# A change to a kernel

A Trainium2 kernel in Tile. Each change is traced through the code before it is run; then its result is given, and at the end why.

## The inputs

From the reference program:

~~~python
D_MODEL = 1024
BATCH = 1
SEQ = 512
DEPTH = 1
D_MIX = D_MODEL
DIFF_WIDTH = D_MIX // 2
DIFF_HEADS = 4
DIFF_QK_DIM = 64
DIFF_V_DIM = DIFF_WIDTH // DIFF_HEADS
NSA_WIDTH = D_MIX - DIFF_WIDTH
NSA_HEADS = 8
NSA_HEAD_DIM = NSA_WIDTH // NSA_HEADS
NSA_KV_HEADS = 2
NSA_GROUP = NSA_HEADS // NSA_KV_HEADS
CMP_BLOCK = 32
CMP_STRIDE = 16
CMP_HIDDEN = 256
SEL_BLOCK = 64
SEL_TOPK = 8
N_LOCAL_BLOCKS = 2
FORCE_BONUS = 1000.0
WINDOW = 512
Q_BLOCK = 128
SEL_Q_BLOCK = 32
RMS_EPS = 1e-6
NEG_BIG = -1e30
COL_DIFF_Q = DIFF_HEADS * 2 * DIFF_QK_DIM
COL_DIFF_K = DIFF_HEADS * 2 * DIFF_QK_DIM
COL_DIFF_V = DIFF_WIDTH
COL_DIFF_Z = DIFF_WIDTH
COL_NSA_Q = NSA_WIDTH
COL_NSA_KV = 6 * NSA_KV_HEADS * NSA_HEAD_DIM
COL_NSA_Z = NSA_WIDTH
COL_NSA_GATE = 3 * NSA_HEADS
IN_COLS = COL_DIFF_Q + COL_DIFF_K + COL_DIFF_V + COL_DIFF_Z + COL_NSA_Q + COL_NSA_KV + COL_NSA_Z + COL_NSA_GATE
D_CONV = 512
CONV_K = 3
N_HEADS = 8
HEAD_DIM = 64
D_ATTN = N_HEADS * HEAD_DIM
N_IDX_HEADS = 8
def setup_inputs(seed=0):
    out = dict(first_inputs(seed))
    for name, value in second_inputs(seed + 1).items():
        if name != "x":
            out[name + "_2"] = value
    return out
def setup_inputs(seed=0):
    import zlib
    import numpy as np
    out = dict(_drawn_inputs(seed))
    spreads = {}
    factors = {'norm_g': 2.673,
     'diff_q_norm_g': 4.71,
     'diff_k_norm_g': 5.756,
     'diff_lambda_q1': 34.09,
     'diff_lambda_k2': 3.112,
     'diff_subln_g': 4.824,
     'nsa_q_norm_g': 8.0,
     'nsa_k_norm_g': 8.0,
     'cmp_pos': 3.667,
     'cmp_b1': 8.0,
     'g_mix_2': 2.696,
     'b_gate_2': 8.0,
     'g_ffn_2': 11.792,
     'g_final_2': 7.745,
     'rel_bias_2': 3.434}
    for name, (base, spread) in spreads.items():
        noise = np.random.default_rng([zlib.crc32(name.encode()), seed]).standard_normal(out[name].shape)
        drawn = base * np.exp(spread * noise) if base else spread * noise
        out[name] = __import__('jax').numpy.asarray(drawn.astype(out[name].dtype))
    for name, factor in factors.items():
        out[name] = (out[name] * factor).astype(out[name].dtype)
    return out
~~~

## The kernel

This version passes the check below. Parts that the changes do not touch are left out, as marked.

~~~python
import contextlib
import heapq
import math
import concourse.bass as bass
import concourse.tile as tile
from concourse import mybir
from concourse.masks import make_identity
F32 = mybir.dt.float32
F32R = mybir.dt.float32r
AF = mybir.ActivationFunctionType
OP = mybir.AluOpType
AX = mybir.AxisListType.X
P = 128
T = 512
NT = 4
D = 1024
EPS = 1e-6
NEG = -1e30
TAKEN = -3e38
D_FF = 2816
LAG1, LAG2, DEPTH, AHEAD = 12000, 4000, 8, 2
LAG = {"hid": 6000, "qr": 7500, "kr": 4000, "q": 6000, "k": 11000, "nk": 9500, "i": 6500, "h": 8000, "pc": 7500, "od": 4000, "or": 3000}
FILL = {"b": 900, "c0": 1200, "c1": 2800, "d0": 2000, "d1": 2000, "d2": 500, "d3": 100, "i": 1100, "n0": 1000, "n1": 600, "n2": 1000, "n3": 5100, "t": 1900}
WAHEAD, LOADS, DNS = 3, 6, 4000.0
RAWS = 2
KF = ("11", "21")
SEQ = "d0 d1 n0 n1 n2 d2 d3 n3"
DRAIN = True
CMPAT = 1
ORDER = "dk0 dQ0 kvc dv0 nQ0:01 nkv0:01 dz nkv1 nz nQ1 dQ1 dk1 dv1"
POOL = {"s": 3, "d": 0, "n": 1, "i": 2, "t": 3, "b": 1, "f": 1}
WARM = 24
XP = 2
SPLITS = 3000
BOTH = 0
TAIL = {"d": 1, "n": 0, "b": 2, "c": 0}
BUFS = {"k8": 13, "k4": 13, "kf": 3, "k2": 19, "kh": 4, "sm": 28}
def span(i):
    return (i + 1) * P
class Kernel:
# ... lines 41 to 52 left out
        self.after = None
# ... lines 54 to 64 left out
    def t(self, cls, shape, dt=F32, name="w"):
        return self.pool.tile(shape, dt, name=name, tag=cls, bufs=BUFS[cls])
    def const(self, shape, name, dt=F32):
        return self.pool.tile(shape, dt, name=name, tag="c_" + name, bufs=1)
    def ps(self, shape, dt=F32, name="ps"):
        return self.psum.tile(shape, dt, name=name, tag="ps", bufs=8)
    def spend(self, ns):
        self.clock += ns
        if self.busy:
            return
        self.busy = True
        while self.pending and self.pending[0][0] <= self.clock:
            fn = heapq.heappop(self.pending)[3]
            fn()
        self.busy = False
    def advance(self):
        self.spend(max(0.0, self.pending[0][0] - self.clock))
    def defer(self, ns, fn, tag=None):
        heapq.heappush(self.pending, (self.clock + ns, self.serial, tag, fn))
        self.serial += 1
    def flush(self, tag=None):
        was, self.busy = self.busy, True
        while True:
            due = [e for e in self.pending if tag is None or e[2] == tag]
            if not due:
                break
            e = min(due, key=lambda e: e[:2])
            self.pending.remove(e)
            heapq.heapify(self.pending)
            e[3]()
        self.busy = was
    def drain(self, tag=None):
        while any(tag is None or e[2] == tag for e in self.pending):
            if not self.step():
                self.advance()
    def dense(self, tag, gen):
        self.queue.append((tag, gen, self.after))
    def step(self):
        while self.queue:
            tag, gen, after = self.queue[0]
            if after is not None and after not in self.done:
                return False
            try:
                next(gen)
                return True
            except StopIteration:
                self.queue.pop(0)
                self.done.add(tag)
        return False
    def later(self, fn, keep):
        self.tails.append(fn)
        while len(self.tails) > keep:
            self.tails.pop(0)()
        return fn
    def settle(self, fn=None):
        while self.tails if fn is None else fn in self.tails:
            self.tails.pop(0)()
    def fill(self, ns):
        self.credit = min(self.credit + ns, ns + 1300)
        while self.credit > 0 and self.queue:
            self.filling = True
            went = self.step()
            self.filling = False
            if not went:
                break
    def ensure(self, *tags):
        for tag in tags:
            while tag not in self.done:
                assert self.step() or tag in self.done, tag
            self.drain(tag) if DRAIN else self.flush(tag)
    def mm(self, out, lhsT, rhs, start, stop):
        self.nc.tensor.matmul(out, lhsT, rhs, start=start, stop=stop, skip_group_check=True)
        n = 1
        for s in rhs.shape[1:]:
            n *= s
        four = rhs.dtype == F32
        self.cost = getattr(self, "cost", 0.0) + (max(n * 1.68, 214.0) if four else max(n, 256) * 0.42)
    def mm3(self, out, a, b, start, stop):
        (ah, al), (bh, bl) = a, b
        self.mm(out, ah, bh, start, False)
        self.mm(out, ah, bl, False, False)
        self.mm(out, al, bh, False, stop)
    def tr(self, out, in_, ident):
        self.nc.tensor.transpose(out, in_, ident)
        self.cost = getattr(self, "cost", 0.0) + (56.0 if in_.dtype == F32R else 109.0)
    def tick(self):
        c, self.cost = getattr(self, "cost", 0.0), 0.0
        if self.filling and not self.busy:
            self.credit -= c
        self.spend(c)
    def unit(self, srcs, nk, n, cls="k4", ns=5160.0):
        self.units.append((srcs, nk, n, cls, ns))
    def _load(self):
        srcs, nk, n, cls, _ = self.units[self.loaded]
        raw = self.t(cls, [P, nk, n], F32, "raw")
        for c0, ap in srcs:
            self.nc.sync.dma_start(raw[:, :, c0:c0 + ap.shape[-1]], ap)
        self.raws[self.loaded] = raw
        self.loaded += 1
    def _split(self):
        _, nk, n, cls, _ = self.units[self.split]
        raw = self.raws.pop(self.split)
        hi = self.t(cls, [P, nk, n], F32R, "whi")
        lo = self.t(cls, [P, nk, n], F32R, "wlo")
        self.nc.scalar.copy(hi, raw)
        every = POOL[self.phase]
        (self.nc.gpsimd if every and self.split and self.split % every == 0 else self.nc.vector).tensor_tensor(
            lo, raw, hi.bitcast(F32), op=OP.subtract)
        self.parts[self.split] = (hi, lo)
        self.split += 1
    def prefetch(self, ahead):
        while self.loaded < min(max(self.taken, self.split) + ahead, len(self.units)):
            self._load()
    def take(self):
        j = self.taken
        self.taken += 1
        self.prefetch(RAWS)
        while self.split < len(self.units) and (
                self.split <= j or sum(u[4] for u in self.units[j + 1:self.split]) < SPLITS):
            if self.split >= self.loaded:
# ... lines 185 to 190 left out
def krows(w, k0, nk, c0, n):
    return w[k0 * P:(k0 + nk) * P, c0:c0 + n].rearrange("(k p) n -> p k n", p=P)
def parts_of(total, step):
    out, k = [], 0
    while k < total:
        out.append((k, min(step, total - k)))
        k += step
    return out
def buckets():
    import numpy as np
    n = np.arange(512)
    large = 16 + (np.log(np.maximum(n, 1).astype(np.float32) / np.float32(16))
                  / np.float32(math.log(128 / 16)) * np.float32(16)).astype(np.int32)
    return np.where(n < 16, n, np.minimum(large, 31))
def build(tc, pool, psum, dram, h):
    nc = tc.nc
    K = Kernel(tc, pool, psum, dram, h)
    t, ps, defer, tick = K.t, K.ps, K.defer, K.tick
    V, A, G = nc.vector, nc.scalar, nc.gpsimd
# ... lines 210 to 217 left out
        def __missing__(self, name):
            self[name] = MAKE[name]()
            return self[name]
    S, MAKE = Lazy(), {}
    def copy(eng, o, i):
        if eng is A:
            A.copy(o, i)
        else:
            eng.tensor_copy(o, i)
    def sm(n=8, name="s"):
        return t("sm", [P, n], F32, name)
    def f32(ap):
        return ap.bitcast(F32)
    def bcast(ap, n):
        return bass.AP(tensor=ap.tensor, offset=ap.offset, ap=[[0, P]] + list(ap.ap))
    def gen_ii(tag, lhs, w, cols, n, parts, evac, packed=True, wr=None, beside=(), cls="k4", ns=5160.0):
        for k0, nk in parts:
# ... lines 235 to 239 left out
            for piece in beside:
                piece.load()
        per = 2 if packed else 1
        def gen():
            banks = None
            for pi, (k0, nk) in enumerate(parts):
# ... lines 246 to 249 left out
                for tt in range(NT):
                    a, bank = tt % per, banks[tt // per]
                    for k in range(nk):
                        K.mm3(bank[:, a, :], lhs(k0 + k, tt), (wh[:, k, :], wl[:, k, :]),
                              pi == 0 and k == 0 and a == 0, last and k == nk - 1)
                    if last and a == per - 1:
                        evac(tt - a, per, bank)
                    tick()
# ... lines 258 to 262 left out
    def gen_i(tag, rhs, w, tiles, evac, nk=8, base=0):
# ... lines 264 to 268 left out
        def gen():
            for grp in groups:
                wh, wl = K.take()
                for gi, m in enumerate(grp):
                    o = ps([P, T], name="acc")
                    for k in range(nk):
                        a = (wh[:, k, gi * P:(gi + 1) * P], wl[:, k, gi * P:(gi + 1) * P])
                        K.mm3(o, a, rhs(k), k == 0, k == nk - 1)
                        if k % 2 and k < nk - 1:
                            tick()
                            yield
# ... lines 280 to 303 left out
    def rms_rows(halves, gB, both=False):
        ss, r = sm(2), sm(1)
        xn = [t("k2", [P, T], F32, "xn") for _ in range(2)]
        for c, a in enumerate(halves):
            junk = t("k2", [P, T], F32, "junk")
            A.activation(junk, a, AF.Square, scale=1.0 / 32.0, accum_out=ss[:, c:c + 1])
        if both:
            (G if both == 2 else V).tensor_tensor(xn[1], halves[1], gB[:, T:], op=OP.mult)
        G.tensor_scalar(r, ss[:, 0:1], ss[:, 1:2], EPS, op0=OP.add, op1=OP.add)
        G.tensor_tensor(r, r, mhalf, op=OP.pow)
        V.scalar_tensor_tensor(xn[0], halves[0], r, gB[:, :T], op0=OP.mult, op1=OP.mult)
        if both:
            A.activation(xn[1], xn[1], AF.Copy, scale=r)
        else:
            V.scalar_tensor_tensor(xn[1], halves[1], r, gB[:, T:], op0=OP.mult, op1=OP.mult)
        return xn
    def new_hT():
        return [[t("k8", [P, 4, T], F32R, "hT") for _ in range(2)] for _ in range(2)]
    def put_hT(xn, tt, hT):
        for b in range(2):
            pt = ps([P, 4, P], name="pt")
            for k in range(4):
                K.tr(pt[:, k, :], xn[b][:, k * P:(k + 1) * P], identF)
            s = slice(tt * P, (tt + 1) * P)
            A.copy(hT[0][b][:, :, s], pt)
            V.tensor_sub(hT[1][b][:, :, s], pt, f32(hT[0][b][:, :, s]))
        tick()
    def lhs_of(name):
        def f(k, tt):
            a = S[name]
            if K.pending:
                K.flush((name, tt))
            s = slice(tt * P, (tt + 1) * P)
            return a[0][k // 4][:, k % 4, s], a[1][k // 4][:, k % 4, s]
        return f
    def rhs_of(name):
        def f(k):
            a = S[name]
            for tt in range(NT if K.pending else 0):
                K.flush((name, tt))
            return a[0][k // 4][:, k % 4, :], a[1][k // 4][:, k % 4, :]
        return f
    xin = [t("kf" if tt < 3 else "k4", [P, D], F32, "xt") for tt in range(NT)]
    gB1 = t("k4", [P, D], F32, "gB")
    def x_load(tt):
        for c in range(XP):
            a = slice(c * D // XP, (c + 1) * D // XP)
            (nc.scalar if tt == 1 else nc.sync).dma_start(xin[tt][:, a], x[tt * P:(tt + 1) * P, a])
# ... lines 352 to 366 left out
    NV = 65
    maskc = K.const([P, T], "maskc")
    DM = K.const([P, T], "DM")
# ... lines 370 to 374 left out
    rel_rows = dram.tile([8, 640], F32, name="rel_rows")
    rel_all = dram.tile([8, P, 640], F32, name="rel_all")
    vec = K.const([P, NV], "vec")
    GD = K.const([P, 64], "GD")
    GN = K.const([P, 3, 64], "GN")
# ... lines 380 to 394 left out
        for c, nm in enumerate(("q1", "k1", "q2", "k2")):
# ... lines 396 to 405 left out
        V.tensor_scalar(maskc, dist, 0.0, NEG, op0=OP.is_gt, op1=OP.mult)
# ... lines 407 to 409 left out
        V.tensor_scalar(cmask, cmask, 0.0, NEG, op0=OP.is_gt, op1=OP.mult)
        V.tensor_scalar(rowok, rowok, 31.0, None, op0=OP.is_ge)
# ... lines 412 to 423 left out
    def relative_rows():
# ... lines 425 to 429 left out
        while a < 512:
            b = a
            while b < 512 and bk[b] == bk[a]:
                b += 1
            G.tensor_copy(rel[:, 512 - b:512 - a], rbT[:, int(bk[a]):int(bk[a]) + 1].to_broadcast([8, b - a]))
# ... lines 435 to 438 left out
    def head_rms(view, n):
        sq = t("k2", [P, n, 64], F32, "sq")
        A.activation(sq, view, AF.Square, scale=0.125)
        ss = sm(8)
        V.tensor_reduce(ss[:, :n], sq, axis=AX, op=OP.add)
        V.tensor_scalar(ss[:, :n], ss[:, :n], EPS, None, op0=OP.add)
        r = sm(8)
        G.tensor_tensor(r[:, :n], ss[:, :n], mhalf.to_broadcast([P, n]), op=OP.pow)
        return r
    def cls(n):
        return "k4" if n > 4 else "k2"
    def pair_split(src, n):
        q = t(cls(n), [P, n, 2, 64], F32R, "qs")
        A.copy(q[:, :, 0, :], src)
        V.tensor_sub(q[:, :, 1, :], src, f32(q[:, :, 0, :]))
        return q
    def dup_split(kn, n):
        kh = t(cls(n), [P, n, 2, 64], F32R, "kh")
        kl = t(cls(n), [P, n, 2, 64], F32R, "kl")
        b = kn[:, :, None, :].to_broadcast([P, n, 2, 64])
        A.copy(kh, b)
        V.tensor_sub(kl, b, f32(kh))
        return kh, kl
    def heads_T(src, n, t0, put, wait, tag):
        def go():
            for a in range(n):
                for eng, dst, srcs in put(a):
                    pt = ps([P, len(srcs), P], F32R, name="pt")
                    for c, s in enumerate(srcs):
                        K.tr(pt[:, c, :], s.rearrange("p l d -> p (l d)"), identR)
                    copy(eng, dst[:, :, (t0 + a) * P:(t0 + a + 1) * P], f32(pt))
            tick()
        defer(wait, go, tag)
    def q_evac(dst, qrow, extra=None):
        def evac(t0, n, bank):
            view = bank[:, :, 0:256].rearrange("p a (c d) -> p a c d", d=64)
            view = view[:, 0] if n == 1 else bank.rearrange("p a (c d) -> p (a c) d", d=64)
            m = 4 * n
            if extra is not None:
                extra(t0, bank)
            r = head_rms(view, m)
            def go():
                V.tensor_mul(r[:, :m], r[:, :m], qsc[:, qrow, 0:n].rearrange("p a c -> p (a c)"))
                qn = t("k2", [P, m, 64], F32, "qn")
                V.tensor_tensor(qn, view, r[:, :m, None].to_broadcast([P, m, 64]), op=OP.mult)
                qs = pair_split(qn, m)
                heads_T(qs, n, t0, lambda a: [(A, S[dst], [qs[:, 4 * a + c] for c in range(4)])], LAG["q"], dst)
            defer(LAG["qr"], go, dst)
        return evac
    def dk_evac(u):
        def evac(t0, n, bank):
            view = bank.rearrange("p a (c d) -> p (a c) d", d=64)
            r = head_rms(view, 8)
            R = t("k2", [P, 8, 64], F32, "R")
            G.tensor_tensor(R, GD[:, None, :].to_broadcast([P, 8, 64]), r[:, :, None].to_broadcast([P, 8, 64]),
                            op=OP.mult)
            def go():
                kn = t("k2", [P, 8, 64], F32, "kn")
                V.tensor_tensor(kn, view, R, op=OP.mult)
                kh, kl = dup_split(kn, 8)
                heads_T(None, n, t0, lambda a: [(A, S["dKd%d" % u], [kh[:, 4 * a + c] for c in range(4)]),
                                                (V, S["dKl%d" % u], [kl[:, 4 * a + c] for c in range(4)])],
                        LAG["k"], "dk%d" % u)
            defer(LAG["kr"], go, "dk%d" % u)
        return evac
    def dv_evac(u):
        def evac(t0, n, bank):
            d = S["dV%d" % u]
            A.copy(d[:, 0, t0:t0 + 2, :], bank)
            V.tensor_sub(d[:, 1, t0:t0 + 2, :], bank, f32(d[:, 0, t0:t0 + 2, :]))
        return evac
    def ng_evac(tt, bank):
        ex = sm(24)
        A.activation(ex, bank[:, 0, 256:280], AF.Exp, scale=-1.0)
        V.tensor_scalar(ex, ex, 1.0, None, op0=OP.add)
        V.reciprocal(gates[:, tt, :], ex)
    def softmax_rows(sc, bias, scale, n, z):
        p = t("k2", [P, T], F32, "p")
        nm = sm(1)
        V.tensor_tensor_reduce(out=p[:, :n], in0=sc[:, :n], in1=bias, scale=-scale, scalar=3e38,
                               op0=OP.add, op1=OP.min, accum_out=nm)
        S["exp"] = A.activation(p[:, :n], p[:, :n], AF.Exp, scale=-1.0, bias=nm, accum_out=z).ins
        return p
    def new_PT():
        return ([t("k4", [P, 2, T], F32R, "PTa") for _ in range(2)],
                [t("k2", [P, 2, 256], F32R, "PTb") for _ in range(2)])
    def probs_T(p, i, PT):
        pt = ps([P, i + 1, P], name="pt")
        for kt in range(i + 1):
            K.tr(pt[:, kt, :], p[:, kt * P:(kt + 1) * P], identF)
        m = min(i + 1, 2)
        pieces = [(pt[:, 0:m], [a[:, 0:m, i * P:(i + 1) * P] for a in PT[0]])]
        if i >= 2:
            pieces.append((pt[:, 2:i + 1], [a[:, 0:i - 1, (i - 2) * P:(i - 1) * P] for a in PT[1]]))
        for src, (dh, dl) in pieces:
            A.copy(dh, src)
            V.tensor_sub(dl, src, f32(dh))
        tick()
    def pv(o, PT, vals, first, last):
        for kt in range(NT):
            b = [a[:, kt, kt * P:] for a in PT[0]] if kt < 2 else [a[:, kt - 2, (kt - 2) * P:] for a in PT[1]]
            K.mm3(o[:, kt * P:], vals(kt), b, first and kt == 0, last and kt == NT - 1)
        tick()
    def pv_pair(o, PT, vals, first, last):
        for kt in range(NT):
            v = vals(kt)
            for c in range(2):
                b = PT[0][c][:, kt, kt * P:] if kt < 2 else PT[1][c][:, kt - 2, (kt - 2) * P:]
                K.mm(o[:, kt * P:], v, b, first and kt == 0 and c == 0, last and kt == NT - 1 and c == 1)
        tick()
    def fold(dst, o):
        low = t("k2", [P, T], F32, "low")
        A.copy(low[0:64], o[64:P])
        V.tensor_tensor(dst, o[0:64], low[0:64], op=OP.add)
    def scores(q, kd, kl, n):
        sc = ps([P, n], name="sc")
        K.mm(sc, q, kd[:, :n], True, False)
        K.mm(sc, q, kl[:, :n], False, True)
        return sc
    flight = [0]
    def enter():
        while flight[0] >= DEPTH:
            K.advance()
        flight[0] += 1
    def silu(name):
        if name + "s" not in S:
            z = S[name + "s"] = S[name]
            A.activation(z, z, AF.Silu)
            if name == "dz":
                for hd in range(4):
                    G.tensor_scalar(z[:, hd, :], z[:, hd, :], vec[:, 28:29], 0.8, op0=OP.mult, op1=OP.mult)
        return S[name]
    held, spread_heads = [], [0]
    def diff_head(hd, fill):
# ... lines 573 to 575 left out
        def finish():
            if "dv%d" % u not in K.done:
                return defer(1000, finish, "diff")
            o = ps([P, T], name="o")
# ... lines 580 to 585 left out
            def sums():
# ... lines 587 to 593 left out
                def spread():
                    if "dz" not in K.done:
                        return defer(1000, spread, "diff")
                    rb = ps([P, 4, P], name="pt")
# ... lines 598 to 603 left out
                    spread_heads[0] += 1
                    while held and spread_heads[0] > 2:
                        oTd_split(held.pop())
                    tick()
# ... lines 608 to 619 left out
            def tail(z=z, pp=pp, n=n):
                rz = sm(2)
                V.reciprocal(rz, z)
                V.tensor_mul(rz, rz, c01)
                G.tensor_scalar(pp[1][:, :n], pp[1][:, :n], rz[:, 1:2], 1.0, op0=OP.mult, op1=OP.mult)
                V.scalar_tensor_tensor(pp[0][:, :n], pp[0][:, :n], rz[:, 0:1], pp[1][:, :n], op0=OP.mult, op1=OP.add)
            K.later(tail, TAIL["d"])
            def go(i=i, p=pp[0], tail=tail):
                K.settle(tail)
                flight[0] -= 1
                if i == 0:
                    st["PT"] = new_PT()
                probs_T(p, i, st["PT"])
                if i == NT - 1:
                    defer(LAG2, finish, "diff")
# ... lines 635 to 641 left out
        for nm in ("dQ%d", "dKd%d", "dKl%d", "nQ%d", "nK%d"):
            MAKE[nm % u] = lambda: t("k8", [P, 4, T], F32R, "qk")
        MAKE["dV%d" % u] = lambda: t("k8", [P, 2, 4, 256], F32R, "dV")
    for nm in ("dz", "nz"):
        MAKE[nm] = lambda: t("k8", [P, 4, T], F32, "z")
    def z_evac(name, m0):
        def evac(m, o):
            A.copy(S[name][:, m - m0, :], o)
        return evac
    def nv_make():
        return t("k4", [P, 2, 4, P], F32R, "nV")
    def nkv_evac(g):
        MAKE["nV%d" % g] = nv_make
        def evac(t0, n, bank):
            kv = bank.rearrange("p a (b v d) -> p (a b) v d", v=2, d=64)
            r = head_rms(kv[:, :, 0, :], 4)
            R = t("k2", [P, 2, 2, 64], F32, "R")
# ... lines 659 to 665 left out
            def go():
                kn = t("k2", [P, 4, 64], F32, "kn")
                V.tensor_tensor(kn, kv[:, :, 0, :], R.rearrange("p a b d -> p (a b) d"), op=OP.mult)
                kh, kl = dup_split(kn, 4)
                heads_T(None, n, t0, lambda a: [(A, S["nK%d" % g], [kh[:, 2 * a], kh[:, 2 * a + 1],
                                                                   kl[:, 2 * a], kl[:, 2 * a + 1]])],
                        LAG["nk"], "nkv%d" % g)
            defer(LAG["kr"], go, "nkv%d" % g)
        return evac
    KC = K.const([P, 64], "KC")
# ... lines 676 to 698 left out
    class Compress:
        def __init__(self, v):
            self.v, self.loaded, self.k0 = v, 0, 0
        def load(self):
            if self.loaded < 16:
                K.unit([(0, krows(cw1[self.v], self.loaded, 4, 0, 256))], 4, 256, ns=860.0)
                self.loaded += 4
        def step(self):
# ... lines 707 to 719 left out
            if self.k0 == 16:
                H = t("k2", [P, 256], F32, "H")
# ... lines 722 to 738 left out
    def cmp_finish():
        for v in range(2):
# ... lines 741 to 757 left out
                def go(kd=kd):
                    pk = ps([P, 64], name="pt")
                    K.tr(pk, kd[0:64].rearrange("p a d -> p (a d)"), identF[0:64, 0:64])
                    A.copy(KC, pk)
                    tick()
                defer(2500, go, "kc")
            else:
# ... lines 765 to 771 left out
                def split():
                    VB = t("k4", [P, 8, P], F32R, "VB")
                    A.copy(VB[:, :, 0:64], VBf)
                    V.tensor_sub(VB[:, :, 64:P], VBf, f32(VB[:, :, 0:64]))
                    S["VB"] = VB
                defer(5000, split, "vb")
            tick()
    def cmp_attention(g):
        st = {}
        def rows(tt):
# ... lines 782 to 794 left out
            def tail():
                V.reciprocal(z, z)
                V.tensor_mul(z, z, gates[:, tt, 4 * g:4 * g + 4])
                if tt == 0:
                    V.tensor_scalar(z, z, rowok, None, op0=OP.mult)
                G.tensor_tensor(s, s, z[:, :, None].to_broadcast([P, 4, 32]), op=OP.mult)
            K.later(tail, TAIL["c"])
            def go():
                K.settle(tail)
                if tt == 0:
                    st["pc"] = ps([P, 4, P], name="pt")
                K.tr(st["pc"][:, tt, :], s.rearrange("p a c -> p (a c)"), identF)
                if tt == NT - 1:
                    PC = [t("k2", [P, T], F32R, "PC") for _ in range(2)]
                    pc = st["pc"].rearrange("p a b -> p (a b)")
                    A.copy(PC[0], pc)
                    V.tensor_sub(PC[1], pc, f32(PC[0]))
                    S["PC%d" % g] = PC
                tick()
# ... lines 814 to 816 left out
    def nsa_pair(j, fill, beside=None):
        g = j // 2
        st = {}
        def finish(item):
# ... lines 821 to 826 left out
            def close():
                second = "og" in st
                if "rows%d" % g not in K.done or second and "nz" not in K.done:
                    return defer(1000, close, "nsa")
                K.flush("pc%d" % g)
# ... lines 832 to 834 left out
                tick()
                if not second:
                    st["og"] = t("k2", [P, T], F32, "og")
                og = st["og"]
# ... lines 839 to 845 left out
        for item in range(4):
            if beside is not None and item == CMPAT:
                beside()
            hd, br = 2 * j + item // 2, item % 2
# ... lines 850 to 857 left out
                def tail(z=z, p=p, n=n, i=i, hd=hd, br=br):
                    V.reciprocal(z, z)
                    G.tensor_scalar(p[:, :n], p[:, :n], z, gates[:, i, 8 * (br + 1) + hd:8 * (br + 1) + hd + 1],
                                    op0=OP.mult, op1=OP.mult)
                K.later(tail, TAIL["n"])
                def go(i=i, p=p, item=item, tail=tail):
                    K.settle(tail)
                    flight[0] -= 1
                    if i == 0:
                        st[item] = new_PT()
                    probs_T(p, i, st[item])
                    if i == NT - 1:
                        defer(LAG2, lambda item=item: finish(item), "nsa")
# ... lines 871 to 875 left out
    def oTd_split(hd):
        a = S["oTd"]
        A.copy(a[0][:, hd, :], S["dz"][:, hd, :])
        V.tensor_sub(a[1][:, hd, :], S["dz"][:, hd, :], f32(a[0][:, hd, :]))
    def X_load(src):
        a = [t("k8", [P, NT, T], F32, "X") for _ in range(2)]
        for c in range(2):
            nc.sync.dma_start(a[c], src[:, c * T:(c + 1) * T].rearrange("(a p) n -> p a n", p=P))
        return a
    x1d = dram.tile([T, D], F32, name="x1d")
    MAKE["X"] = lambda: X_load(x)
    def X_store(tt, halves):
        for c in range(2):
            nc.sync.dma_start(x1d[tt * P:(tt + 1) * P, c * T:(c + 1) * T], halves[c])
        if tt == NT - 1:
            S.pop("X")
            MAKE["X"] = lambda: X_load(x1d)
    def pair_lhs(name):
        def f(k, tt):
            s = slice(tt * P, (tt + 1) * P)
            return S[name][0][:, k, s], S[name][1][:, k, s]
        return f
    def add_X(c0):
        def evac(t0, n, bank):
            xs = S["X"][c0 // T][:, t0:t0 + n, c0 % T:c0 % T + 256]
            V.tensor_tensor(xs, bank, xs, op=OP.add)
        return evac
    def add_rows(tt, banks):
        halves = []
        for c in range(2):
            xs = S["X"][c][:, tt, :]
            V.tensor_tensor(xs, banks[c], xs, op=OP.add)
            halves.append(xs)
        return halves
    def gain(name):
        g = t("k4", [P, D], F32, "gB")
        nc.sync.dma_start(g, bcast(h[name][0] if name != "g_final_2" else h[name], D))
        return g
    for nm in ("g_mix_2", "g_ffn_2", "g_final_2"):
        MAKE[nm] = lambda nm=nm: gain(nm)
    def next_norm(gname, tag, store=None):
        def evac(tt, banks):
            halves = add_rows(tt, banks)
            if store is not None:
                store(tt, halves)
            xn = rms_rows(halves, S[gname])
            defer(LAG["h"], lambda: put_hT(xn, tt, S[tag]), (tag, tt))
        return evac
# ... lines 924 to 940 left out
    for nm in ORDER.split():
        nm, _, b = nm.partition(":")
# ... lines 943 to 946 left out
    K.after, nm, k0 = ends[early]
    for c0 in range(0, D, 256):
        gen_ii("%s%d" % (nm, c0), pair_lhs(nm), w_out, [(c0, 256)], 256, [(0, 4)], add_X(c0), wr=k0)
    K.after, nm, k0 = ends[final]
# ... lines 951 to 955 left out
        for nm in ("iQ%d", "bQ%d"):
            MAKE[nm % u] = lambda: t("k8", [P, 4, T], F32R, "qk")
    for nm in ("iK", "bK"):
        MAKE[nm] = lambda: t("k4", [P, 2, T], F32R, "bK")
    def bv_make():
        return t("k2", [P, 4, P], F32R, "bV")
    MAKE["bV"] = bv_make
    def i_evac(u):
        def evac(tt, n, bank):
            qs = pair_split(bank[:, 0, 0:256].rearrange("p (c d) -> p c d", d=64), 4)
            heads_T(None, 1, tt, lambda a: [(A, S["iQ%d" % u], [qs[:, c] for c in range(4)])], LAG["i"], "idx")
            if u == 0:
                kh, kl = dup_split(bank[:, :, 256:320], 1)
                heads_T(None, 1, tt, lambda a: [(V, S["iK"], [kh[:, 0], kl[:, 0]])], LAG["i"], "idx")
            else:
                A.activation(iws[:, tt, :], bank[:, 0, 256:264], AF.Copy, scale=8 ** -0.5 * 64 ** -0.5)
        return evac
    def bq_evac(u):
        def evac(tt, n, bank):
            src = bank[:, 0, 0:256].rearrange("p (c d) -> p c d", d=64)
            qs = t("k2", [P, 4, 2, 64], F32R, "qs")
            A.activation(qs[:, :, 0, :], src, AF.Copy, scale=0.125)
            V.scalar_tensor_tensor(qs[:, :, 1, :], src, 0.125, f32(qs[:, :, 0, :]), op0=OP.mult, op1=OP.subtract)
            heads_T(None, 1, tt, lambda a: [(A, S["bQ%d" % u], [qs[:, c] for c in range(4)])], LAG["i"], "bq")
            if u == 0:
                kh, kl = dup_split(bank[:, :, 256:320], 1)
                heads_T(None, 1, tt, lambda a: [(V, S["bK"], [kh[:, 0], kl[:, 0]])], LAG["i"], "bq")
            else:
                v = S["bV"]
                A.copy(v[:, tt, 0:64], bank[:, 0, 256:320])
                V.tensor_sub(v[:, tt, 64:P], bank[:, 0, 256:320], f32(v[:, tt, 0:64]))
        return evac
    MAKE["yc"] = lambda: [t("k8", [P, 4, T], F32R, "yc") for _ in range(2)]
    for c in range(4):
        MAKE["sg%d" % c] = lambda: t("k8", [P, 4, T], F32, "sg")
    def conv_evac(m, o):
        kind, c = m // 4, m % 4
        if kind == 1:
            S["cc"] = t("k2", [P, T], F32, "cc")
            A.copy(S["cc"], o)
        elif kind == 2:
            u = t("k2", [P, T], F32, "cu")
            V.tensor_tensor(u, o, S["cc"], op=OP.mult)
            y = t("k2", [P, T], F32, "cy")
            w = [vec[:, 16 + 4 * k + c:17 + 4 * k + c] for k in range(3)]
            A.activation(y, u, AF.Copy, scale=w[2])
            V.scalar_tensor_tensor(y[:, 1:], u[:, :T - 1], w[1], y[:, 1:], op0=OP.mult, op1=OP.add)
            V.scalar_tensor_tensor(y[:, 2:], u[:, :T - 2], w[0], y[:, 2:], op0=OP.mult, op1=OP.add)
            S["cy"] = y
        else:
            y = S["cy"]
            V.tensor_tensor(y, o, y, op=OP.mult)
            yh, yl = [a[:, c, :] for a in S["yc"]]
            A.copy(yh, y)
            V.tensor_sub(yl, y, f32(yh))
    def gate_evac(m, o):
        sg = S["sg%d" % (m // 4)][:, m % 4, :]
        if m < 8:
            S["sig"] = A.activation(sg, o, AF.Sigmoid, bias=vec[:, m:m + 1]).ins
        else:
            A.copy(sg, o)
    def ya_evac(m, o):
        sg = S["sg%d" % (m // 4)][:, m % 4, :]
        V.tensor_tensor(sg, o, sg, op=OP.mult)
    MAKE["m"] = lambda: [[t("k8", [P, 4, T], F32R, "mg") for _ in range(2)] for _ in range(2)]
    def yb_evac(m, o):
        mg = t("k2", [P, T], F32, "mg1")
        V.tensor_tensor(mg, o, S["sg%d" % (2 + m // 4)][:, m % 4, :], op=OP.mult)
        G.tensor_tensor(mg, mg, S["sg%d" % (m // 4)][:, m % 4, :], op=OP.add)
        mh, ml = [a[m // 4][:, m % 4, :] for a in S["m"]]
        A.copy(mh, mg)
        V.tensor_sub(ml, mg, f32(mh))
    def rhs4(name):
        def f(k):
            return S[name][0][:, k, :], S[name][1][:, k, :]
        return f
    K.after = None
    gen_ii("idx0", h2l, w_in2, [(2176, 256), (2688, 64)], 320, thirds, i_evac(0), packed=False)
    gen_ii("idx1", h2l, w_in2, [(2432, 256), (2752, 8)], 264, thirds, i_evac(1), packed=False)
    gen_ii("bq0", h2l, w_in2, [(1536, 256), (2048, 64)], 320, thirds, bq_evac(0), packed=False)
    gen_ii("bq1", h2l, w_in2, [(1792, 256), (2112, 64)], 320, thirds, bq_evac(1), packed=False)
    gen_i("conv", h2r, w_in2, [4, 8, 0, 5, 9, 1, 6, 10, 2, 7, 11, 3], conv_evac)
    gen_i("ga", h2r, w_in2, list(range(8)), gate_evac, base=2760)
    gen_i("ya", rhs4("yc"), wa, list(range(8)), ya_evac, nk=4)
    gen_i("gb", h2r, w_in2, list(range(8, 16)), gate_evac, base=2760)
    K.after = "dsa"
    MAKE["at"] = lambda: [t("k8", [P, 4, T], F32R, "at") for _ in range(2)]
    gen_i("yb", rhs4("at"), wb, list(range(8)), yb_evac, nk=4)
    for c0 in range(0, D, 256):
        gen_ii("wo2%d" % c0, lhs_of("m"), w_out2, [(c0, 256)], 256, [(0, 4)], add_X(c0))
    m_lhs = lhs_of("m")
    gen_tt("wo2", lambda k, tt: m_lhs(k + 4, tt), (w_out2, 4), 4, lambda tt, banks: rows_evac(tt, banks))
    K.after = None
    doubles = list(range(11))
    chunks = [(0, 2)] + [(f, 4) for f in range(2, 22, 4)]
    def final_evac(tt, banks):
        halves = add_rows(tt, banks)
        o = rms_rows(halves, S["g_final_2"], True)
        for c in range(2):
            nc.sync.dma_start(out[tt * P:(tt + 1) * P, c * T:(c + 1) * T], o[c])
    def act_make():
        return [t("k8", [P, 4, T], F32R, "act") for _ in range(2)]
    for f0, nf in chunks:
        MAKE["act%d" % f0] = act_make
        lhs = pair_lhs("act%d" % f0)
        K.after = "full%d" % f0
        if f0 + nf < 22:
            for c0 in range(0, D, 256):
                gen_ii("dn%d_%d" % (f0, c0), lhs, wd, [(c0, 256)], 256, parts_of(nf, 2), add_X(c0), wr=f0,
                       cls="k2", ns=DNS)
        else:
            gen_tt("dn", lhs, (wd, f0), nf, final_evac)
    def split_of(src, eng, name, early=False):
        if early:
            both = t("k8", [P, 2, 4, 256], F32R, name + "h")
            hi, lo = both[:, 0], both[:, 1]
        else:
            hi, lo = t("k4", [P, 4, 256], F32R, name + "h"), t("k4", [P, 4, 256], F32R, name + "l")
        A.copy(hi, src)
        eng.tensor_tensor(lo, src, f32(hi), op=OP.subtract)
        return hi, lo
    class Pair:
        def __init__(self, d):
            self.d, self.w, self.b, self.raw = d, {}, {}, None
            self.prepared = 0
        def fetch(self, nm):
            r = t("kf" if nm in KF else "k4", [P, 4, 256], F32, "raw")
            nc.sync.dma_start(r, krows(wg if nm[1] == "1" else wu, 4 * (nm[0] == "2"), 4, self.d * 256, 256))
            return r
        def load(self):
            if self.raw is None:
                self.raw = {nm: self.fetch(nm) for nm in ("11", "21", "12", "22")}
        def begin(self):
            for n, nm in (("1", "11"), ("2", "21")):
                self.w[n] = split_of(self.fetch(nm), V, "w", self.d == 0)
            self.prepared = 2
        def prepare(self, upto):
            steps = ("1", "2", "6", "5", "7", "4", "3")
            self.load()
            R = self.raw
            while self.prepared <= upto and self.prepared < 7:
                n = steps[self.prepared]
                if n == "1":
                    src = R["11"]
                elif n == "2":
                    src = R["21"]
                elif n == "6":
                    self.t1, self.t2 = [t("k4", [P, 4, 256], F32, "sum") for _ in range(2)]
                    V.tensor_tensor(self.t1, R["12"], R["11"], op=OP.subtract)
                    V.tensor_tensor(self.t2, R["22"], self.t1, op=OP.subtract)
                    src = self.t2
                elif n == "5":
                    src = self.t1
                elif n == "7":
                    V.tensor_tensor(R["12"], R["12"], R["22"], op=OP.subtract)
                    src = R["12"]
                elif n == "4":
                    V.tensor_tensor(R["21"], R["21"], self.t2, op=OP.subtract)
                    src = R["21"]
                else:
                    src = R["22"]
                self.w[n] = split_of(src, V, "w")
                self.prepared += 1
        def product(self, n, bank, first):
            wh, wl = self.w.pop(n)
            a = S["hA" + {"1": "11", "2": "12", "3": "S4", "4": "22", "5": "S1", "6": "S2", "7": "S3"}[n]]
            for f in range(2):
                for k in range(4):
                    s = slice(f * P, (f + 1) * P)
                    K.mm3(bank[:, f, :], (wh[:, k, s], wl[:, k, s]), (a[:, 0, k, :], a[:, 1, k, :]),
                          first and f == 0 and k == 0, True)
            tick()
        def keep(self, bank):
            s = t("k2", [P, 2, 256], F32, "part")
            A.copy(s, bank)
            return s
        def add(self, bank, part):
            s = t("k2", [P, 2, 256], F32, "gu")
            V.tensor_tensor(s, bank, part, op=OP.add)
            return s
        def close(self, c, gate, up):
            f0 = next(a for a, n in chunks if a <= 2 * self.d < a + n)
            act, r = S["act%d" % f0], 2 * self.d - f0
            sg = gate if c == 0 else t("k2", [P, 2, 256], F32, "sl")
            A.activation(sg, gate, AF.Silu)
            V.tensor_tensor(sg, up, sg, op=OP.mult)
            hi, lo = [a[:, r:r + 2, c * 256:(c + 1) * 256] for a in act]
            A.copy(hi, sg)
            V.tensor_sub(lo, sg, f32(hi))
        def step(self, n):
            b = self.b
            if n in "125":
                b[n] = ps([P, 2, 256], name="acc")
                self.product(n, b[n], True)
            if n == "1":
                self.p1 = self.keep(b["1"])
            elif n == "2":
                self.gate0 = self.add(b["2"], self.p1)
            elif n == "6":
                self.product(n, b["1"], False)
                self.u2 = self.keep(b["1"])
            elif n == "7":
                self.product(n, b["1"], False)
                u3 = self.keep(b["1"])
                self.up1 = self.add(b["5"], u3)
            elif n == "4":
                self.product(n, b["1"], False)
                self.close(1, b["1"], self.up1)
            elif n == "3":
                self.product(n, b["5"], False)
                self.close(0, self.gate0, self.add(b["5"], self.u2))
    for nm in ("11", "12", "22", "S1", "S2", "S3", "S4"):
        MAKE["hA" + nm] = lambda: t("k8", [P, 2, 4, 256], F32R, "hA")
    rows3, sums3 = {}, {}
    pairs = [Pair(d) for d in doubles]
    def put_hA(tt):
        xn, c = rows3[tt], tt % 2
        if tt < 2:
            blocks = [("11", xn[0]), ("12", xn[1])]
        else:
            s = sums3[tt]
            blocks = [("S2", s[1]), ("S1", s[0]), ("S3", s[2]), ("22", xn[1]), ("S4", s[3])]
        for nm, src in blocks:
            pt = ps([P, 4, P], name="pt")
            for k in range(4):
                K.tr(pt[:, k, :], src[:, k * P:(k + 1) * P], identF)
            hi, lo = [S["hA" + nm][:, a, :, c * P:(c + 1) * P] for a in range(2)]
            A.copy(hi, pt)
            V.tensor_sub(lo, pt, f32(hi))
            tick()
    def rows_evac(tt, banks):
        rows3[tt] = rms_rows(add_rows(tt, banks), S["g_ffn_2"])
        defer(LAG["h"] if tt < 2 else 1e9, lambda: put_hA(tt), ("h3", tt))
        if tt < 2:
            pairs[tt].begin()
        else:
            xn, x0 = rows3[tt], rows3[tt - 2]
            s = sums3[tt] = [t("k2", [P, T], F32, "xs") for _ in range(4)]
            V.tensor_tensor(s[0], xn[0], xn[1], op=OP.add)
            V.tensor_tensor(s[1], s[0], x0[0], op=OP.subtract)
            V.tensor_tensor(s[2], xn[0], x0[0], op=OP.subtract)
            V.tensor_tensor(s[3], x0[1], s[1], op=OP.subtract)
    def feed_forward():
        plan = [(0, "1"), (0, "2"), (1, "1"), (1, "2"), (0, "6"), (0, "5"), (0, "7"), (1, "6"), (0, "4"), (0, "3"),
                (1, "5"), (1, "7"), (2, "1"), (1, "4"), (1, "3")]
        for d in doubles[2:]:
            plan += [(d, n) for n in "2657"] + ([(d + 1, "1")] if d + 1 < 11 else []) + [(d, "4"), (d, "3")]
        need = [(d, "1265743".index(n)) for d, n in plan]
        start, lead = plan.index((0, "3")) + 1, plan.index((2, "3")) + 1
        due = [0.0] * start + [16.0 * (j + 1 - start) / (lead - start) for j in range(start, lead)]
        due += [16.0 + 16.0 * (j + 1 - lead) / 7 for j in range(lead, len(plan))]
        for tt in range(2):
            K.flush(("h3", tt))
        went = 0
        for j, (d, n) in enumerate(plan):
            for tt, at in ((2, 2), (3, 4)):
                if j == at:
                    K.flush(("h3", tt))
            for a in range(j, min(j + WAHEAD, len(plan))):
                pairs[need[a][0]].prepare(need[a][1])
            for a in range(j, min(j + LOADS, len(plan))) if j > 1 else ():
                pairs[plan[a][0]].load()
            if n not in "12":
                for tt in range(2, NT):
                    K.flush(("h3", tt))
            pairs[d].step(n)
            if n == "3":
                K.done.update("full%d" % f0 for f0, nf in chunks if f0 + nf == 2 * d + 2 and d < 10)
            while went < int(due[j] + 1e-6) and K.step():
                went += 1
        K.done.add("full18")
    K.prefetch(1)
    x_load(2)
    K.prefetch(2)
    x_load(3)
    K.prefetch(3)
    for tt in range(NT):
        halves = [xin[tt][:, 0:T], xin[tt][:, T:D]]
        xn = rms_rows(halves, gB1, BOTH)
        if tt == 0:
            K._split()
        put_hT(xn, tt, S["hT"])
        if tt:
            K.step()
    constants()
    K.ensure("dQ0", "dk0")
    def compressed(g):
        if g == 0:
            K.ensure(*[b.split(":")[0] for b in ORDER.split() if ":" in b])
            K.drain("hid")
            K.drain("kc")
        rows = cmp_attention(g)
        for tt in range(NT):
            rows(tt)
            K.fill(FILL["c%d" % g])
        K.done.add("rows%d" % g)
    needs = {"d0": ("dQ0", "dk0"), "d2": ("dQ1", "dk1"), "n0": ("nQ0", "nkv0"), "n2": ("nQ1", "nkv1")}
    jobs = SEQ.split()
    left = [job for job in jobs if job[0] == early]
    for job in jobs:
        kind, c = job[0], int(job[1])
        K.ensure(*needs.get(job, ()))
        K.phase = kind
        if kind == "d":
            diff_head(c, FILL[job])
        else:
            nsa_pair(c, FILL[job], None if c % 2 else lambda: compressed(c // 2))
        if kind == early:
            left.remove(job)
        elif left == []:
            left = None
            K.ensure(early + "z")
            if early == "d":
                K.ensure("dv1")
            K.flush(ends[early][0])
            K.done.add(ends[early][0])
    K.drain()
    K.done.add(ends[final][0])
    K.ensure("wo")
    def index_scores(i, fill):
        n = span(i)
        acc = t("k2", [P, T], F32, "acc")
        for hd in range(8):
            sc = scores(S["iQ%d" % (hd // 4)][:, hd % 4, i * P:(i + 1) * P], S["iK"][:, 0], S["iK"][:, 1], n)
            r = t("k2", [P, T], F32, "r")
            A.activation(r[:, :n], sc, AF.Relu)
            V.scalar_tensor_tensor(acc[:, :n], r[:, :n], iws[:, i, hd:hd + 1],
                                   maskc[:, T - n:] if hd == 0 else acc[:, :n], op0=OP.mult, op1=OP.add)
            tick()
            K.fill(fill)
        return acc
    def top_mask(i, acc, fill):
        n = span(i)
        for _ in range(16):
            m8 = sm(8)
            V.max(m8, acc[:, :n])
            V.match_replace(acc[:, :n], m8, acc[:, :n], TAKEN)
            K.fill(fill)
        V.tensor_scalar(S["M"][:, i - 1, :n], acc[:, :n], TAKEN, NEG, op0=OP.not_equal, op1=OP.mult)
    MAKE["M"] = lambda: t("k8", [P, 3, T], F32, "M")
    dsa_steps = [(hd, i) for hd in range(8) for i in range(NT)]
    bias = {}
    def dsa_bias(k):
        if k >= len(dsa_steps):
            return
        hd, i = dsa_steps[k]
        n = span(i)
        if i == 0:
            S["tb"] = t("k2", [P, T], F32, "tb")
            nc.sync.dma_start(S["tb"], bass.AP(tensor=rel_all.tensor, offset=rel_all.offset + hd * P * 640 + 127,
                                               ap=[[639, P], [1, T]]))
        bias[k] = t("k2", [P, T], F32, "bm")
        G.tensor_tensor(bias[k][:, :n], S["tb"][:, T - n:],
                        maskc[:, T - n:] if i == 0 else S["M"][:, i - 1, :n], op=OP.add)
    def dsa_head(hd, fill):
        st = {}
        def finish():
            e = hd % 2
            o = ps([P, T], name="o")
            pv_pair(o, st["PT"], lambda kt: S["bV"][:, kt, :], True, True)
            if e == 0:
                S["ob"] = t("k2", [P, T], F32, "ob")
            fold(S["ob"][64 * e:64 * e + 64], o)
            if e:
                S["last"] = A.copy(S["at"][0][:, hd // 2, :], S["ob"]).ins
                V.tensor_sub(S["at"][1][:, hd // 2, :], S["ob"], f32(S["at"][0][:, hd // 2, :]))
        for i in range(NT):
            n = span(i)
            enter()
            k = NT * hd + i
            dsa_bias(k + AHEAD)
            z = sm(1)
            sc = scores(S["bQ%d" % (hd // 4)][:, hd % 4, i * P:(i + 1) * P], S["bK"][:, 0], S["bK"][:, 1], n)
            with tc.issue_after(S["sig"]):
                p = softmax_rows(sc, bias.pop(k)[:, :n], 1.0, n, z)
            def tail(z=z, p=p, n=n):
                V.reciprocal(z, z)
                G.tensor_scalar(p[:, :n], p[:, :n], z, 1.0, op0=OP.mult, op1=OP.mult)
            K.later(tail, TAIL["b"])
            def go(i=i, p=p, tail=tail):
                K.settle(tail)
                flight[0] -= 1
                if i == 0:
                    st["PT"] = new_PT()
                probs_T(p, i, st["PT"])
                if i == NT - 1:
                    defer(LAG2, finish)
# ... lines 1343 to 1371 left out
NAMES = [
# ... lines 1373 to 1377 left out
def emit(tc, h, stage="all"):
    with tc.tile_pool(name="sb", bufs=1) as pool, \
            tc.tile_pool(name="ps", bufs=1, space=bass.MemoryType.PSUM) as psum, \
            tc.tile_pool(name="dr", bufs=1, space=bass.MemoryType.DRAM) as dram, \
            contextlib.nullcontext():
        build(tc, pool, psum, dram, h)
def kernel(**inputs):
# ... lines 1385 to 1389 left out
    for name in NAMES:
        a = np.ascontiguousarray(inputs[name])
        arrays["in_" + name] = a
        h[name] = nc.dram_tensor("in_" + name, a.shape, mybir.dt.from_np(a.dtype), kind="ExternalInput").ap()
    h["out"] = nc.dram_tensor("out_0", (1, T, D), F32, kind="ExternalOutput").ap()
# ... lines 1395 to 1399 left out
~~~

## The check

Each version is built for the chip and then run in the instruction-level simulator with its race detector on. The run must end, and the outputs must be finite and agree with the reference within bounds. A version can fail by a data race, a semaphore race, a deadlock, NaN or inf, wrong values, a read of memory that it has not written, or a refusal by the build. The simulator fills memory that was never written with NaN and refuses most reads of bytes that still belong to an earlier tile. Tile gives a tile its slot at its first write; tiles of one tag take their slots in the order in which the code first writes them, while other ready work may be reordered; a deadlock over slots is found when the kernel is built.

## Change 1, to the kernel above

~~~diff
--- before.py
+++ after.py
@@ -1087,10 +1087,12 @@
                 self.raw = {nm: self.fetch(nm) for nm in ("11", "21", "12", "22")}
         def begin(self):
             for n, nm in (("1", "11"), ("2", "21")):
-                self.w[n] = split_of(self.fetch(nm), V, "w", self.d == 0)
+                self.w[n] = split_of(self.fetch(nm), V, "w", self.d != 1)
             self.prepared = 2
         def prepare(self, upto):
             steps = ("1", "2", "6", "5", "7", "4", "3")
+            if self.prepared > upto:
+                return
             self.load()
             R = self.raw
             while self.prepared <= upto and self.prepared < 7:
@@ -1187,7 +1189,8 @@
         rows3[tt] = rms_rows(add_rows(tt, banks), S["g_ffn_2"])
         defer(LAG["h"] if tt < 2 else 1e9, lambda: put_hA(tt), ("h3", tt))
         if tt < 2:
-            pairs[tt].begin()
+            for p in ((0, 2), (1,))[tt]:
+                pairs[p].begin()
         else:
             xn, x0 = rows3[tt], rows3[tt - 2]
             s = sums3[tt] = [t("k2", [P, T], F32, "xs") for _ in range(4)]
@@ -1196,10 +1199,10 @@
             V.tensor_tensor(s[2], xn[0], x0[0], op=OP.subtract)
             V.tensor_tensor(s[3], x0[1], s[1], op=OP.subtract)
     def feed_forward():
-        plan = [(0, "1"), (0, "2"), (1, "1"), (1, "2"), (0, "6"), (0, "5"), (0, "7"), (1, "6"), (0, "4"), (0, "3"),
-                (1, "5"), (1, "7"), (2, "1"), (1, "4"), (1, "3")]
+        plan = [(0, "1"), (0, "2"), (2, "1"), (2, "2"), (1, "1"), (1, "2"), (0, "6"), (0, "5"), (0, "7"), (1, "6"),
+                (0, "4"), (0, "3"), (1, "5"), (1, "7"), (1, "4"), (1, "3")]
         for d in doubles[2:]:
-            plan += [(d, n) for n in "2657"] + ([(d + 1, "1")] if d + 1 < 11 else []) + [(d, "4"), (d, "3")]
+            plan += [(d, n) for n in "2657"[d == 2:]] + ([(d + 1, "1")] if d + 1 < 11 else []) + [(d, "4"), (d, "3")]
         need = [(d, "1265743".index(n)) for d, n in plan]
         start, lead = plan.index((0, "3")) + 1, plan.index((2, "3")) + 1
         due = [0.0] * start + [16.0 * (j + 1 - start) / (lead - start) for j in range(start, lead)]
@@ -1208,13 +1211,14 @@
             K.flush(("h3", tt))
         went = 0
         for j, (d, n) in enumerate(plan):
-            for tt, at in ((2, 2), (3, 4)):
+            for tt, at in ((2, 4), (3, 6)):
                 if j == at:
                     K.flush(("h3", tt))
             for a in range(j, min(j + WAHEAD, len(plan))):
                 pairs[need[a][0]].prepare(need[a][1])
             for a in range(j, min(j + LOADS, len(plan))) if j > 1 else ():
-                pairs[plan[a][0]].load()
+                if not (plan[a][0] == 2 and plan[a][1] in "12"):
+                    pairs[plan[a][0]].load()
             if n not in "12":
                 for tt in range(2, NT):
                     K.flush(("h3", tt))
~~~

### Trace

1. Hunks, in order.
 - `begin`: `split_of(..., self.d != 1)`. Pairs 0 and 2 take tag k8 (one `both` tile per product), pair 1 takes k4.
 - `prepare`: returns before `self.load()` when `prepared > upto`. This moves raw loads (kf, k4).
 - `rows_evac`: tt=0 begins pairs 0 and 2, tt=1 begins pair 1. Two more k8 tiles, two more kf raws.
 - `plan`: (2,"1"),(2,"2") move to indices 2 and 3, and the d=2 tail loses "2". This alters the PSUM tag ps, the k2 tiles `part`/`gu`, and `due`.
 - Flush points of h3 go from j=2,4 to j=4,6.
 - `load` lookahead skips (2,"1") and (2,"2").

2. Plan by hand.
 - 0 (0,1), 1 (0,2), 2 (2,1), 3 (2,2), 4 (1,1), 5 (1,2), 6 (0,6), 7 (0,5), 8 (0,7), 9 (1,6), 10 (0,4), 11 (0,3), 12 (1,5), 13 (1,7), 14 (1,4), 15 (1,3).
 - `"2657"[d == 2:]` is "657" for d=2 and "2657" otherwise, so 16 (2,6), 17 (2,5), 18 (2,7), 19 (3,1), 20 (2,4), 21 (2,3), 22 (3,2) and so on.
 - Is any product lost or doubled? (2,1) and (2,2) occur once. (3,1) comes from d=2's tail and (3,2) from d=3. Every pair d has 1,2,6,5,7,4,3, and `need` still indexes "1265743" to match `steps`.
 - `start`=12 and `lead`=22. `due` has 12+10+rest entries, which is len(plan).

3. Are the moved products' operands written?
 - Products "1" and "2" read `hA11` and `hA12`, filled by `put_hA(0)` and `put_hA(1)`. `for tt in range(2): K.flush(("h3", tt))` runs before j=0, so both column halves exist.
 - `hAS2` and the others are first read at j=6. `put_hA(2)` is flushed at j=4 and `put_hA(3)` at j=6, before `pairs[d].step(n)`. No early read.

4. Are the weights there under their names? `begin` sets `self.w["1"]` and `self.w["2"]` for pairs 0, 2 and 1, with `prepared = 2`. At j=2, `product` pops pair 2's "1". Its early form is `both[:, 0]`, `both[:, 1]`, each [P,4,256], indexed `wh[:, k, s]` as for pair 0. `for p in ((0, 2), (1,))[tt]` gives 0,2 then 1, so `begin` runs once per pair. The local `p` is not captured by the deferred lambda, which uses `tt`.

5. k8, 13 slots.
 - During wo2: X 2, `m` at most 4, w of pairs 0 and 2 makes 4, hA11 and hA12 make 2. That is 12 at most, and `m`'s first half is dead after the `wo2%d` groups. The class of `gen_tt`'s weights is left out.
 - At j=4, `put_hA(2)` makes five more hA: X 2 + hA 7 + w 4 = 13 even with no w released. Products 0 to 3 precede it in code and need only hA11, hA12 and PSUM, so w frees regardless.
 - `act0` at j=10: 9+2=11. `act2` at j=14: 13. `act6` at (3,"4"), j=27, needs `act0` free: `full0` is set at j=11, and `due` reaches 16 at j=21, the same step count the old plan gave by its lead. `gen_ii`'s yields are partly left out. Fits.

6. kf, 3 slots. Do the begin raws fit? Each is read only by `A.copy` and the V subtract of `split_of`, whose k8 or k4 targets have room. The fourth raw waits for the first split.
 - Loads next. At j=0,1 nothing loads: the `prepare` calls return, and the load loop needs j>1. At j=2, prepare touches indices 2 to 4 and returns. The load loop then covers 2 to 7: indices 2,3 are skipped, 4 is pair 1, 6 is pair 0. So pair 1 loads before pair 0.
 - kf order is 11(1), 21(1), 11(0), 21(0), and the fourth has no slot. Who frees one? 11(0) is last read by `V.tensor_tensor(self.t1, R["12"], R["11"], ...)` for pair 0, at j=4's prepare. It needs 12(0), whose DMA follows 21(0) in code on `nc.sync`.
 - Does this close a cycle? Only if the sync stream stays in code order behind 21(0). 12(0) and 22(0) have tag k4, so the per-tag first-write order does not tie them to 21(0), and ready work may pass it. Then t1(0) runs, 11(0) is released, and 21(0) is fetched. Pair 0's "6" does not read 21(0). It closes on reordering between tags, a narrower margin than the old load order, where 12(0) preceded the blocked DMA.

7. k4, 13 slots, since 12(0) must have one. Live at j=2: pair 1's begin w 4, `gB` of g_ffn at most 1, then 12(1), 22(1), 12(0), 22(0): 9.
 - j=4: t1, t2, w6(0): 13 at worst. w5(0) at j=5 needs two: `gB` ends with rows_evac(3), and pair 1's four go with products at j=4,5, which need only hA11/hA12.
 - j=7: 12(1), 22(1), 22(0), t2(0), w5, w7 make 8, plus t1, t2, w6 of pair 1 make 12.
 - j=8: w5(0) is freed by j=7's product, w4(0) comes in, 12. j=11: pair 2's raws arrive, about 10. No wait here depends on a later write.
 - kf for pair 2 at j=11: 11(1) was freed by prepare "6" at j=7 and 21(0) by "4" at j=8. Pair 3 loads at j=14, after prepare of (2,"6") in the same iteration and of (1,"4") at j=12. Closed.

8. k2, 19 slots. Delaying the h3 flush keeps five tiles for each of tt=2,3 (xn[1] and four sums): 10. Up to j=3 come gate0(0), gate0(2), p1(2): 13. With `DNS` 4000 against `SPLITS` 3000, about one dn unit is split ahead (2) plus `RAWS` 2 raws: 17. j=4 returns five, j=6 five more. gate0(2) stays to j=21 as one extra slot. Fits.

9. PSUM, 8 banks. At j=3: b1(0), b1(2) held, b2 banks freed by `add`. At j=6, b1 of three pairs plus the transposes' `pt`. At j=10: b1(0), b5(0), b1(1), b1(2), 4. From j=12: b1(1), b5(1), b1(2) plus dn's two banks, perhaps four with the next group: 7. At j=19: b1(2), b5(2), b1(3).
 - Could holding b1(2) from j=2 to j=20 spoil its sums? The Trainium skill's PSUM page says `first_mm` clears only its own 2 KiB bank in the written quadrants. Each `acc` tile is a full bank (2·256·4 bytes), so other groups cannot touch its bits. f=1 finds bits clear and overwrites, and "6" then adds.

10. Do values stay right? `keep(b["1"])` follows product "1" before "6" accumulates; `gate0` comes from p1; `u2`, `up1` follow in the old order per pair. State lives on each `Pair`, so pair 2's early p1 and gate0 are not overwritten. `close` for d=2 uses `act2`, r=2; `full2` is set at (2,"3"), j=21, after (1,"3"), j=15.

11. Weighing. The operands, names and counts hold. No access lacks a tracked dependency. The riskiest new place is the inverted load of step 6, where 21(0) waits for kf; it closes by `V.tensor_tensor(self.t1, R["12"], R["11"], ...)` releasing 11(0), with 12(0) drawn from another tag. If the scheduler held the sync stream in code order, the failure would be a build-time slot deadlock. The forecast is a pass, with D as the alternative.

Verdict before the run: it passes the check (chance of passing: 75 in 100).

### Result

The version passed the check.

## Why change 1 passed

A near version deadlocked:

~~~text
DeadlockException: Deadlock detected!
Tile raw_8657 (needed by I-8658, InstDMACopy from kernel.py::1083) is waiting for a slot of tag 'kf' of pool 'sb' (bufs=3); all of that tag's slots are held by raw_8647, raw_8649, raw_8655.
If the tiles on a line above must be live at the same time, raise bufs= for their tag or give some of them another tag.
  line 1398, in kernel: with tile.TileContext(nc, schedule_with_timeline_sim=True) as tc:
~~~

From that version to this one:

~~~diff
--- before.py
+++ after.py
@@ -1218,5 +1218,6 @@
                 pairs[need[a][0]].prepare(need[a][1])
             for a in range(j, min(j + LOADS, len(plan))) if j > 1 else ():
-                pairs[plan[a][0]].load()
+                if not (plan[a][0] == 2 and plan[a][1] in "12"):
+                    pairs[plan[a][0]].load()
             if n not in "12":
                 for tt in range(2, NT):
~~~

The tight place is tag `kf`, three slots, filled in code order by `fetch` for "11" and "21". With `if not (plan[a][0] == 2 and plan[a][1] in "12")`, the load loop at j=2 loads pair 1, then pair 0: 11(1), 21(1), 11(0), with 21(0) waiting. `V.tensor_tensor(self.t1, R["12"], R["11"], op=OP.subtract)` for pair 0 frees 11(0). It needs 12(0), which is `k4` and not tied to `kf`'s order. The early return in `prepare` keeps pair 2 from loading sooner.

The near version lacks the skip, so j=2 meets (2,"1") first and loads pair 2, then pair 1. Its message shows raw_8657 waiting for `kf`, held by raw_8647, raw_8649 and raw_8655. By fetch order and spacing these are likely 11(2), 21(2), 11(1), with 21(1) waiting. Their releases follow pair 2's and pair 1's `t1` and `t2`. Those `k4` tiles come after pair 0's `t1`, which needs 11(0), queued in `kf` behind 21(1): a cycle.

The rule comes from the task's statement of the check (first writes of one tag keep code order); the message confirms the slots.

On a chip. No chip run of this version is shown, and a pass in the simulator leaves that open.

The trace in hindsight. Step 6 decided it: it ran the j=2 load loop, found four `kf` tiles for three slots, and named the subtraction that frees 11(0). The recounts agree: plan indices, `start` 12, `lead` 22, 13 of `k8`, 13 then 12 of `k4`, 17 of `k2`. The run settles step 6's doubt whether the blocked 21(0) would hold back 12(0): the build found no deadlock. Step 6 says indices 2 and 3 are skipped but does not follow what loading pair 2 there would do; the near version shows it. Steps 5 and 8 lean partly on left-out `gen_tt`, `gen_ii` and `take`.

To carry over. When products are moved earlier in a plan that also drives lookahead loads, list the raw tiles of each tag in first-write order, and check that the first blocked tile's slot is freed by an instruction whose inputs and output tile do not queue behind that tile.
